# A change to a kernel

A Trainium2 kernel in raw Bass. Each change is traced through the code before it is run; then its result is given, and at the end why.

## The inputs

From the reference program:

~~~python
D_MODEL = 1024
BATCH = 1
SEQ = 256
DEPTH = 1
CTX_LEN = 256
GRID_W = 64
EPS = 1e-6
HG_HEADS = 4
HG_DK = 128
HG_DV = 128
HG_KDIM = HG_HEADS * HG_DK
HG_WIDTH = HG_HEADS * HG_DV
CHUNK = 32
HY_WIDTH = 512
HY_SHORT = 3
HY_EMB = 33
HY_FILTER_HIDDEN = 64
HY_FILTER_SCALE = 0.05
HY_DECAY_TARGET = 1e-2
HY_FAST_PCT = 0.3
HY_SLOW_PCT = 1.5
SPLIT_POINTS = (HG_KDIM, 2 * HG_KDIM, 3 * HG_KDIM, 3 * HG_KDIM + HG_WIDTH,
                3 * HG_KDIM + 2 * HG_WIDTH, 3 * HG_KDIM + 2 * HG_WIDTH + 3 * HY_WIDTH)
IN_WIDTH = 3 * HG_KDIM + 2 * HG_WIDTH + 3 * HY_WIDTH + 2 * D_MODEL
N_GROUPS = 4
EXPERTS_PER_GROUP = 8
TOP_K = 2
D_EXPERT = 512
F32 = jnp.float32
DEPTH_2 = 2
N_RET_HEADS = 4
RET_HEAD_DIM = 128
N_GLA_HEADS = 4
GLA_KEY_DIM = 64
GLA_VAL_DIM = 128
GLA_GATE_RANK = 16
GLA_GATE_NORM = 16.0
D_FF = 4 * D_MODEL
CHUNK_2 = 64
ROPE_BASE = 10000.0
LN2 = 0.6931471805599453
RET_W = N_RET_HEADS * RET_HEAD_DIM
GLA_K = N_GLA_HEADS * GLA_KEY_DIM
MIX_W = RET_W + GLA_V
def setup_inputs(seed=0):
    out = dict(first_inputs(seed))
    for name, value in second_inputs(seed + 1).items():
        if name != "x":
            out[name + "_2"] = value
    return out
def setup_inputs(seed=0):
    import zlib
    import numpy as np
    out = dict(_drawn_inputs(seed))
    spreads = {}
    factors = {'ctx': 8.0,
     'c_ctx': 8.0,
     'ada_b': 3.046,
     'norm1_g': 3.208,
     'hgrn_lb': 4.907,
     'hgrn_norm_g': 6.71,
     'hy_conv_b': 8.0,
     'hy_filt_b1': 3.816,
     'hy_filt_freq1': 5.273,
     'hy_filt_freq2': 6.138,
     'moe_router_g_b': 28.287,
     'moe_router_e_b': 24.729,
     'norm1_g_2': 4.085,
     'gla_gate_b_2': 3.722,
     'gla_norm_g_2': 8.0,
     'norm2_g_2': 4.344,
     'final_g_2': 2.712,
     'norm2_g': 2.979}
    for name, (base, spread) in spreads.items():
        noise = np.random.default_rng([zlib.crc32(name.encode()), seed]).standard_normal(out[name].shape)
        drawn = base * np.exp(spread * noise) if base else spread * noise
        out[name] = jnp.asarray(drawn.astype(out[name].dtype))
    for name, factor in factors.items():
        out[name] = (out[name] * factor).astype(out[name].dtype)
    return out
~~~

## The kernel

This version passes the check below. Parts that the changes do not touch are left out, as marked.

~~~python
from contextlib import ExitStack
import numpy as np
import concourse.bass as bass
from concourse import mybir
F32 = mybir.dt.float32
F32R = mybir.dt.float32r
BF16 = mybir.dt.bfloat16
I32 = mybir.dt.int32
ALU = mybir.AluOpType
ACT = mybir.ActivationFunctionType
AX = mybir.AxisListType
P = 128
D = 1024
KT = D // P
L = 256
# ... lines 16 to 34 left out
RING = 4
MRING = 8
# ... lines 37 to 40 left out
VOFF = {}
_n = 0
for _name, _w in VEC:
    VOFF[_name] = (_n, _n + _w)
    _n += _w
NVEC = _n
# ... lines 47 to 59 left out
        return np.concatenate([np.sin(a), np.cos(a)], axis=-1)
# ... lines 61 to 118 left out
def build(nc, T, out):
    ctx = ExitStack()
    with ctx:
        def sb(name, shape, dt=F32):
            return ctx.enter_context(nc.sbuf_tensor(name, shape, dt))
        sems = {}
        def S(name):
            if name not in sems:
                sems[name] = ctx.enter_context(nc.semaphore(name))
            return sems[name]
        base = sb("base", [P, 2 * P + 2 * L + 16])
        vecs = sb("vecs", [P, NVEC])
# ... lines 131 to 133 left out
        mod = sb("mod", [P, 3, 48, 2])
        gsc = sb("gsc", [P, 3, 2, KT, 2])
        RS = sb("RS", [P, 2 * L])
        lbc = sb("lbc", [P, 40])
# ... lines 138 to 143 stand in the diff
                return once.enter_context(nc.sbuf_tensor(name, shape, dt))
            ring = [shared(f"ring{s}", [P, KT * 512]) for s in range(RING)]
            X = shared("X", [P, KT, 2 * L])
# ... lines 147 to 156 left out
        full = [ctx.enter_context(nc.semaphore(f"full{s}")) for s in range(MRING)]
        used = S("ring_used")
        out_sem = S("out_stored")
        def vec(name, a=0, n=1):
            lo = VOFF[name][0] + a
            return vecs[:, lo:lo + n]
        def A(off, n):
            assert off + n <= AR, (off, n)
            return ar[:, off:off + n]
        def AR3(off, a, b):
# ... lines 167 to 173 stand in the diff
        L1 = MLP0 + 32
# ... lines 175 to 185 stand in the diff
            return w[bass.ds(a, n), :].rearrange("(k p) n -> p k n", p=P)
        def slot(n):
            return ring[n % RING][:, :]
        def arrived(n):
            return 16 * (n // RING + 1) - (0 if n < MOE else 16 * (NMOE // RING - NMOE // MRING))
        def low(n):
            return ring_r[n % RING][:, :]
        def as_cols(n, w=512, slot=slot):
            return slot(n)[:, 0:KT * w].rearrange("p (k n) -> p k n", k=KT)
        def as_rows(n, slot=slot):
# ... lines 196 to 218 left out
        def _(sp):
            def load(n, src, dst, loop=None):
                if n in (L0, L0 + 2):
                    sp.wait_ge(used, freed(n + 1))
                elif loop is not None or n >= RING:
                    sp.wait_ge(used, (0 if loop is None else loop) + (n - RING + 1))
                sp.dma_start(dst, src).then_inc(full[n % RING], 16)
            for n in range(RING):
                load(n, cols(T["ada_w"], n * 512, 512), as_cols(n))
# ... lines 228 to 234 stand in the diff
            load(MERGE, rows(T["w_proj_a"], 0, 512), as_rows(MERGE))
            load(MERGE + 1, rows(T["w_proj_b"], 0, 512), as_rows(MERGE + 1))
# ... lines 237 to 239 left out
            def expert(c, name, e):
                if c < RING:
                    sp.wait_ge(used, MOE + c - RING + 1)
# ... lines 243 to 246 left out
                elif c >= MRING:
                    sp.wait_ge(used, MOE + c - MRING + 1)
                k = 4 if name == "moe_w_down" else KT
                sp.dma_start(eslot(c).rearrange("p (k n) -> p k n", k=k), T[name][e].rearrange("(p k) n -> p k n", p=P))\
                    .then_inc(full[c % MRING], 16)
# ... lines 252 to 264 left out
            with sp.If(more > 0):
                sp.wait_ge(used, MOE + NMOE)
# ... lines 267 to 367 left out
        RS1 = A(23968, L)
# ... lines 369 to 388 left out
        ROWT = [b2t[:, 2688:2944], b2t[:, 2944:3200]]
# ... lines 390 to 396 stand in the diff
        third_w = [[A3(18848, 2, L), A3(19360, 2, L)], [X[:, 0:2, L:2 * L], X[:, 2:4, L:2 * L]]]
        fourth_w = [[A3(19872, 2, L), A3(20384, 2, L)], [X[:, 4:6, L:2 * L], X[:, 6:8, L:2 * L]]]
# ... lines 399 to 424 left out
        Hh = AR3(18848, KT, 512)
# ... lines 426 to 432 stand in the diff
            return KT - 4 if call == 5 else KT - 2
# ... lines 434 to 441 left out
        def phase_end(eng, name, wait=True):
# ... lines 443 to 452 left out
        def _(pe):
            pend = [0]
            tiles = [0]
            def mm(o, l, r, start=True, stop=True, inc=None):
# ... lines 457 to 459 left out
                elif pend[0]:
                    ins.then_inc(used, pend[0])
# ... lines 462 to 499 left out
            def ada(n, g, bank, v=0, V=1, ncols=512, turns=0, blk=1, release=True):
                o = ps[bank]
                chunk_in(n, turns)
                if v == 0:
                    pe.wait_ge(S("ada_out"), g + 1)
                for k in range(KT):
                    q, w = 32 * (k % 4), 14 + 16 * k - 2 * v
                    mm(o[q:q + 32, 0:ncols], silc[blk][:, w:w + 32], as_cols(n, ncols)[:, k, :], v == 0 and k < 4, v == V - 1 and k >= 4,
                       inc="ada_rows" if v == V - 1 and k == KT - 1 else None)
                if release:
                    chunk_used()
            def ada_turn(g, bank, row, V=1, ncols=512):
                pe.wait_ge(S("ada_rows_out"), g + 1)
                m = ncols // P
                for t in range(m):
                    mm(ps[bank][:, 2 * V * t:2 * V * (t + 1)], mrow[row][:, t * P:(t + 1) * P], fold[:, 0:2 * V],
                       inc="ada_turned" if t == m - 1 else None)
# ... lines 517 to 611 left out
            for d in range(2):
# ... lines 613 to 620 left out
                for hh in range(2):
# ... lines 622 to 630 stand in the diff
                    for h in range(HG_H):
# ... lines 632 to 671 left out
# ... lines 672 to 678 stand in the diff
            def spectrum_half(f):
                if f:
                    pe.wait_ge(S("y_spec"), 1)
                for part in range(2):
# ... lines 683 to 689 stand in the diff
# ... lines 690 to 694 left out
# ... lines 695 to 718 stand in the diff
# ... lines 719 to 734 left out
            pe.drain().then_inc(used, 1)
            pe.drain().then_inc(used, 1)
# ... lines 737 to 896 left out
            for l, first, mlp in ((0, L0, MLP0), (1, L1, MLP1)):
                W = 2 * L if l == 0 else L
                for j in range(7):
# ... lines 900 to 934 left out
# ... lines 935 to 941 stand in the diff
# ... lines 942 to 1105 left out
                def mlp_pair(i):
                    n = mlp
                    turns = i * (32 if l == 0 else 16)
                    for u in range(2):
                        j = i * 2 + u
                        opening = (i, u) == (0, 0)
                        def hid(nt, k):
                            c = slice(nt * P, (nt + 1) * P)
                            mm3(ps[nt][:, 0:W], (W1h_cols[:, k, c], as_cols(n, slot=low)[:, k, c]), (Hh[:, k, 0:W], Hl[:, k, 0:W]),
                                k == 0, k == KT - 1, "hid_mm" if k == KT - 1 else None)
# ... lines 1116 to 1122 stand in the diff
                            w1 = (W1h_cols, as_cols(n, slot=low))
# ... lines 1124 to 1151 left out
                        for nt, ks in [(t, (0, 1, 2)) for t in range(3)] + [(t, (3,)) for t in range(3)] + [(t, (0, 1, 2, 3)) for t in range(3, KT)]:
# ... lines 1153 to 1157 left out
                            for k in ks:
                                mm3(ps[MLP_BANK[nt % 4]][:, 0:W], (W2h_rows[:, k, c], as_rows(n, slot=low)[:, k, c]), (HAh[:, k, 0:W], HAl[:, k, 0:W]),
                                    k == 0, k == 3, "mlp_mm" if k == 3 else None)
# ... lines 1161 to 1170 stand in the diff
                flush()
# ... lines 1172 to 1178 left out
        def _(act):
# ... lines 1180 to 1183 left out
            def link(ins):
                own[0] += 1
                ins.then_inc(S("act_own"), 1)
                act.wait_ge(S("act_own"), own[0])
# ... lines 1188 to 1214 left out
            def ada_rows(g, bank, row, ncols=512):
                act.wait_ge(S("ada_rows"), g + 1)
                A_(mrow[row][:, 0:ncols], ps[bank][:, 0:ncols], ACT.Copy).then_inc(S("ada_rows_out"), 1)
# ... lines 1218 to 1272 left out
            for j, c in enumerate(WIN_ORDER[:8]):
# ... lines 1274 to 1287 left out
                if c in (1, 2):
                    d = c - 1
                    tables()
                    act.wait_ge(S("tile_free"), tiles[0])
# ... lines 1292 to 1299 stand in the diff
                if c == 5:
                    scan_exps(1)
            phase_end(act, "projected")
            for d in range(2):
                for j in range(4):
                    act.wait_ge(S("turned"), 4 * d + j + 1)
                    o = (KDN, KEN)[j // 2][:, (j % 2) * 4:(j % 2) * 4 + 4, :]
                    A_(o, ps[j][:, :].rearrange("p (a b) -> p a b", a=4), ACT.Copy).then_inc(S("turned_out"), 1)
# ... lines 1308 to 1326 left out
            for tb in range(2):
                act.wait_ge(S("tokens_passed"), tb + 1)
                A_(UN[:, tb, :], ps[4 + tb][:, :], ACT.Copy).then_inc(S("un_ready"), 1)
            def merge_high(m):
                act.wait_ge(full[(MERGE + m) % RING], arrived(MERGE + m))
                for a in range(2):
                    A_(MERGEh[m][a], slot(MERGE + m)[:, 2048 * a:2048 * (a + 1)], ACT.Copy).then_inc(S("high_copied"), 1)
            gate_tiles(10, 2)
            merge_high(0)
            gate_tiles(12, 2)
# ... lines 1337 to 1343 stand in the diff
            tables()
# ... lines 1345 to 1350 left out
            for i, b in enumerate(TURNED):
                act.wait_ge(S("tokens_passed"), 2 + i + 1)
                A_(by_blocks(HB[:, 0, b // 2, :], b % 2), ps[b][:, :].rearrange("t (p k) -> t k p", k=KT), ACT.Copy).then_inc(S("h_natural"), 1)
            for tb in range(TB):
                act.wait_ge(S("h_rest"), 3 + tb)
                A_(HB[:, 1, tb, :], HN[:, tb, :], ACT.Copy).then_inc(S("h_natural"), 1)
            act.wait_ge(S("b2_in"), 16)
            for k in range(KT):
                square(k, L, CSQ, X[:, :, L:2 * L]).then_inc(S("squares"), 1)
# ... lines 1360 to 1363 left out
            def gathered_out(e):
                act.wait_ge(S("gathered"), e + 1)
                A_(HGs[e % 2], ps[4 + e % 2][:, :].rearrange("p (a b) -> p a b", a=KT), ACT.Copy).then_inc(S("hg_ready"), 1)
# ... lines 1367 to 1370 left out
            def expert_pair(p):
                for u in range(2):
                    act.wait_ge(S("gate_up"), 2 * p + u + 1)
                    A_(SILs[u], ps[6 + u][:, :].rearrange("p (a b) -> p a b", a=FT)[:, :, CAP:2 * CAP], ACT.Silu).then_inc(S("silu"), 1)
# ... lines 1375 to 1378 left out
                for nb in range(2):
                    act.wait_ge(S("down"), 2 * p + nb + 1)
                    A_(YSh[:, nb * 512:(nb + 1) * 512], ps[6 + nb][:, :], ACT.Copy, scale=WSL).then_inc(S("ys_high"), 1)
# ... lines 1382 to 1391 left out
            gathered_out(2)
# ... lines 1393 to 1398 stand in the diff
            with act.If(more > 0):
                with act.Fori(0, more) as q:
                    with act.Fori(0, NX) as e:
                        g = q * NX + e
                        act.wait_ge(S("gathered"), NX + g + 1)
                        A_(HG, ps[4][:, :], ACT.Copy).then_inc(S("over_gather_out"), 1)
                        act.wait_ge(S("gate_up"), NX + g + 1)
                        A_(SIL, ps[5][:, 0:256].rearrange("p (a b) -> p a b", a=FT), ACT.Silu).then_inc(S("silu"), 1)
# ... lines 1407 to 1409 left out
                        A_(YS[0:CAP, 512:1024], ps[7][0:CAP, :], ACT.Copy).then_inc(S("over_out"), 1)
            act.wait_ge(S("experts_done"), 1)
            for nb in range(2):
                for tb in range(TB):
                    A_(NAT[:, tb, nb * 512:(nb + 1) * 512], ps[2 * tb + nb][:, :], ACT.Copy).then_inc(S("h_natural"), 1)
# ... lines 1415 to 1425 left out
            for i, (k, side) in enumerate(REST):
                shift(1, 0, k, side, Hh)
                if i == 6:
                    act.wait_ge(S("tokens_passed"), 10 + KT)
                    link(A_(RS1, ps[5][:, 0:L], ACT.Ln, bias=vec("eps")))
# ... lines 1431 to 1436 stand in the diff
                def head_exps(h):
# ... lines 1438 to 1440 left out
                    A_(q, q, ACT.Exp).then_inc(S("r_exp"), 1)
# ... lines 1442 to 1450 stand in the diff
                            take(RK[:, nt, :], o[:, :])
# ... lines 1452 to 1461 left out
                        elif j == 6:
# ... lines 1463 to 1468 stand in the diff
                            head_exps(h)
# ... lines 1470 to 1472 left out
                def keys_out(h):
                    act.wait_ge(S("rk_turned"), l * RT_H + h + 1)
                    A_(RKN[h % 2], ps[4][:, 0:2 * P].rearrange("p (a b) -> p a b", a=2), ACT.Copy).then_inc(S("rk_out"), 1)
                def state_out(h):
                    act.wait_ge(S("r_state"), l * RT_H + h + 1)
                    A_(RST[h % 2], ps[4][:, L:2 * L].rearrange("p (a b) -> p a b", a=2), ACT.Copy).then_inc(S("r_state_out"), 1)
# ... lines 1479 to 1489 left out
                def gate_soft(d):
# ... lines 1491 to 1493 left out
                    A_(GLg[d], GLg[d], ACT.Ln, bias=vec("one")).then_inc(S("g_soft"), 1)
# ... lines 1495 to 1545 left out
                def high_w1(n):
                    for a in range(2):
                        s = slice(2048 * a, 2048 * (a + 1))
                        A_(W1h[:, s], slot(n)[:, s], ACT.Copy).then_inc(S("w_high"), 1)
                for a in range(2):
                    A_(YTh[:, 4 * a:4 * a + 4, 0:W], YT[:, 4 * a:4 * a + 4, 0:W], ACT.Copy).then_inc(S("high_copied"), 1)
                n = (MLP0, MLP1)[l]
                act.wait_ge(full[n % RING], arrived(n))
                high_w1(n)
                for k in range(KT):
                    act.wait_ge(S("w_out_added"), 8 * l + k + 1)
                    square(k, W).then_inc(S("squares"), 1)
                    if l and k == 3:
                        act.wait_ge(full[(MLP1 + 1) % RING], arrived(MLP1 + 1))
                        A_(W2h, slot(MLP1 + 1), ACT.Copy).then_inc(S("w_high"), 1)
# ... lines 1561 to 1563 left out
                def mlp_pair(i):
                    for u in range(2):
                        if not (isinstance(i, int) and u == 0):
                            n, turns, chunks, back = mlp_chunks(l, u, 0, i)
                            act.wait_ge(full[n % RING], arrived(n) + turns)
                            act.wait_ge(used, n - back + 1 + chunks)
                            high_w1(n)
                        if not (l and isinstance(i, int) and u == 0):
                            n, turns, chunks, back = mlp_chunks(l, u, 1, i)
                            act.wait_ge(full[n % RING], arrived(n) + turns)
                            act.wait_ge(used, n - back + 1 + chunks)
                            A_(W2h, slot(n), ACT.Copy).then_inc(S("w_high"), 1)
                        for nt in range(4):
# ... lines 1577 to 1579 left out
                            act.wait_ge(S("hid_relu"), n)
# ... lines 1581 to 1589 stand in the diff
                tables()
                for k in range(KT):
                    act.wait_ge(S("mlp_bank_free"), 66 * l + 2 + 56 + k + 1)
                    square(k, W).then_inc(S("squares"), 1)
                    if l == 0 and 1 <= k <= 4:
                        c, a = (k - 1) // 2, (k - 1) % 2
                        n = L1 + 2 * c
                        if a == 0:
                            act.wait_ge(full[n % RING], arrived(n))
                        if k == 1:
                            act.wait_ge(used, MLP0 + 28 + 1)
                        A_(NEXTh[k - 1], slot(n)[:, 2048 * a:2048 * (a + 1)], ACT.Copy).then_inc(S("high_copied"), 1)
# ... lines 1602 to 1605 left out
        def _(pool):
            G = nc.gpsimd
            def bring(dst, src, sem):
                pool.dma_start(dst, src).then_inc(S(sem), 16)
# ... lines 1610 to 1626 left out
            bring(A3(0, KT, L), tall(T["pos"]), "x_in")
            bring(X[:, :, L:2 * L], tall(T["ctx"]), "x_in")
            add_squares(0, 2 * L)
# ... lines 1630 to 1635 stand in the diff
            phase_end(pool, "hyena")
            bring(X[:, :, L:2 * L], tall(T["ctx_2"]), "b2_in")
            bring(mtab, T["moe"], "tables_in")
# ... lines 1639 to 1646 left out
            pool.wait_ge(full[L0 % RING], arrived(L0))
            pool.wait_ge(used, freed(L0 + 1))
            G.tensor_copy(low(L0 + 1), slot(L0)).then_inc(S("pool_ready"), 1)
            pool.wait_ge(S("pool_ready"), 2)
            G.tensor_tensor(low(L0), slot(L0), low(L0 + 1).bitcast(F32), ALU.subtract).then_inc(full[(L0 + 1) % RING], 16)
# ... lines 1652 to 1662 stand in the diff
# ... lines 1663 to 1669 left out
# ... lines 1670 to 1680 stand in the diff
# ... lines 1681 to 1685 left out
                def low_w1(i, u, halves=range(2)):
                    n = mlp_chunks(l, u, 0, i)[0]
                    for a in halves:
                        s = slice(2048 * a, 2048 * (a + 1))
                        pool.wait_ge(S("w_high"), 24 * l + (i * 2 + u) * 3 + a + 1)
                        G.tensor_tensor(low(n)[:, s], slot(n)[:, s], W1h[:, s].bitcast(F32), ALU.subtract).then_inc(S("w1_split"), 1)
                pool.wait_ge(S("y_ready"), 10 * l + KT + 2)
# ... lines 1693 to 1700 stand in the diff
                        if not (isinstance(i, int) and u == 0):
# ... lines 1702 to 1713 left out
        def _(dve):
# ... lines 1715 to 1717 left out
            def link(ins):
                own[0] += 1
                ins.then_inc(S("dve_own"), 1)
                dve.wait_ge(S("dve_own"), own[0])
            def bc(ap, shape):
                return ap.broadcast_to(shape)
            def take_chunk(b, g, bank, c0, V=1, ncols=512):
                dve.wait_ge(S("ada_turned"), g + 1)
                m = ncols // P
                lo = VOFF["ada_b" if b == 0 else "ada_b2"][0] + (48 if b == 2 else 0)
                V_ = V * m
                nc.vector.tensor_tensor(mod[:, b, bass.ds(c0, V_), :].rearrange("p (v t) s -> p v t s", v=V),
                                        ps[bank][:, 0:2 * V_].rearrange("p (t v s) -> p v t s", t=m, v=V),
                                        bc(vecs[:, bass.ds(c0 + lo, V_)].rearrange("p (v t) -> p v t", v=V).unsqueeze(3), [P, V, m, 2]), ALU.add)\
                    .then_inc(S("ada_out"), 1)
            def gains(b, ws=(0, 1)):
                for w in ws:
                    g = vec(("n1", "n1_2", "n1_2")[b] if w == 0 else ("n2", "n2_2", "n2_2")[b], 8 if b == 2 else 0, 8)
                    link(V.scalar_tensor_tensor(gsc[:, b, w], mod[:, b, 24 * w + 8:24 * w + 16, :], 1.0,
                                                bc(g.unsqueeze(2), [P, KT, 2]), ALU.add, ALU.mult))
# ... lines 1738 to 1866 left out
            def convolve(i):
                link(V.tensor_scalar(CV[:, i, :], HYt[:, i, :], vec("conv_w", 12 + i), vec("conv_b", i), ALU.mult, ALU.add))
                link(V.scalar_tensor_tensor(CV[:, i, 1:L], HYt[:, i, 0:L - 1], vec("conv_w", i), CV[:, i, 1:L], ALU.mult, ALU.add))
# ... lines 1870 to 1877 stand in the diff
# ... lines 1878 to 1900 left out
            def merge_low(m, a):
                c = slice(2048 * a, 2048 * (a + 1))
                dve.wait_ge(S("high_copied"), 2 + 2 * m + a + 1)
# ... lines 1904 to 1931 left out
            for nt in range(KT):
# ... lines 1933 to 1938 left out
                V.tensor_tensor(MIXl[:, nt, :], MIX[:, nt, :], MIXh[:, nt, :].bitcast(F32), ALU.subtract).then_inc(S("merged"), 1)
# ... lines 1940 to 1949 stand in the diff
            for t in range(KT):
                dve.wait_ge(S("out_mm"), t + 1)
                V.scalar_tensor_tensor(X[:, t, 0:L], ps[4 + t % 2][:, 0:L], mod[:, 0, 16 + t, 0:1], X[:, t, 0:L],
# ... lines 1953 to 1960 left out
            for i, b in enumerate(TURNED):
                dve.wait_ge(S("h_natural"), i + 1)
                V.tensor_tensor(by_blocks(HN[:, b // 2, :], b % 2), ps[b][:, :].rearrange("t (p k) -> t k p", k=KT),
                                by_blocks(HB[:, 0, b // 2, :], b % 2), ALU.subtract).then_inc(S("h_rest"), 1)
# ... lines 1965 to 2087 left out
                        V.tensor_copy(SWT[0:CAP, :], ps[4][0:CAP, 0:L]).then_inc(S("over_weights"), 1)
# ... lines 2089 to 2095 stand in the diff
                dve.wait_ge(used, n + 1 - RING + 1)
                link(V.tensor_copy(low(n + 1)[:, 0:c], slot(n)[:, 0:c]))
                V.tensor_tensor(low(n)[:, 0:c], slot(n)[:, 0:c], low(n + 1)[:, 0:c].bitcast(F32), ALU.subtract)\
                    .then_inc(full[(n + 1) % RING], 16)
# ... lines 2100 to 2112 left out
            for i in range(len(REST) + 1):
# ... lines 2114 to 2117 left out
                if i:
                    k, side = REST[i - 1]
                    half = low_half(1, 0, k, side)
                    if side == 0:
# ... lines 2122 to 2128 stand in the diff
                first = (L0, L1)[l]
                if l:
# ... lines 2131 to 2138 stand in the diff
                        i = V.tensor_tensor(ROT[:, 2 * a:2 * a + 2, :], bc(RSIN.unsqueeze(1), [P, 2, L]),
                                            ps[4 + 2 * m + a][:, :].rearrange("p (a b) -> p a b", a=2), ALU.mult)
                    link(i)
# ... lines 2142 to 2155 stand in the diff
                phase_end(dve, f"l{l}_in")
                def head_prep(h):
# ... lines 2158 to 2167 left out
                    V.tensor_tensor(q, q, bc(RQ[:, h, 0:L].unsqueeze(1), [P, 2, L]), ALU.mult).then_inc(S("r_prep"), 1)
# ... lines 2169 to 2264 left out
                def add(t, o, gate):
                    for s in range(W // L):
                        i = V.scalar_tensor_tensor(X[:, t, s * L:(s + 1) * L], o[:, s * L:(s + 1) * L], mod[:, 1 + l, gate + t, s:s + 1],
                                                   X[:, t, s * L:(s + 1) * L], ALU.mult, ALU.add)
                    return i
                n = first + 17
# ... lines 2271 to 2277 stand in the diff
                V.tensor_tensor(low(n), slot(n), WOh.bitcast(F32), ALU.subtract).then_inc(S("y_ready"), 1)
# ... lines 2279 to 2296 left out
                def mlp_pair(i):
                    for u in range(2):
                        closing = isinstance(i, int) and (i, u) == (3, 1)
                        dotted = l == 0 and not (isinstance(i, int) and (i, u) == (0, 0))
                        if dotted:
                            dve.wait_ge(S("silu_c"), 2)
# ... lines 2303 to 2306 left out
                        if dotted:
                            dve.wait_ge(S("hid_out"), (i * 2 + u) * 4 + 4)
                            dots(i, u, range(4, 6))
                        for t in range(KT):
# ... lines 2311 to 2321 stand in the diff
                def dots(i, u, blocks):
                    n0, turns = MLP0 + 4 * u + 1, i * 32
                    for q in blocks:
                        n = n0 + q // 3
# ... lines 2326 to 2332 stand in the diff
                        d.then_inc(S("dots"), 1)
                mlp_pair(0)
                with dve.Fori(1, 3) as i:
# ... lines 2336 to 2343 stand in the diff
                    next_low(0)
                    phase_end(dve, "l0_mlp")
            dve.wait_ge(S("rms_ready"), ncall + 1)
            for k in range(KT):
                V.scalar_tensor_tensor(X[:, k, 0:L], X[:, k, 0:L], vec("fin2", k), RS[:, 0:L], ALU.mult, ALU.mult).then_inc(S("finished"), 1)
            phase_end(dve, "l1_mlp")
_OUTS = [((1, L, D), "float32")]
def kernel(**inputs):
# ... lines 2352 to 2358 stand in the diff
    for name in ("ada_w", "w_in", "w_proj_a", "w_proj_b", "w_out", "hy_filt_w1", "hy_filt_w2", "hy_filt_w3"):
        arrays[name] = I[name][0]
    for name in ("moe_w_gate", "moe_w_up", "moe_w_down"):
        a = I[name]
        arrays[name] = a.reshape(NX, *a.shape[3:])
    for name in ("ada_w_2", "w_in_2", "w_out_2", "w_mlp1_2", "w_mlp2_2"):
# ... lines 2365 to 2370 stand in the diff
    gup = np.zeros((LAYERS, 2, 2 * RANK, GL_H * GL_K), np.float32)
    gup[:, 0, 0:RANK] = I["gla_gate_up_2"][:, 0]
# ... lines 2373 to 2393 left out
    T = {}
# ... lines 2395 to 2397 left out
        T[name] = nc.dram_tensor("in_" + name, a.shape, mybir.dt.from_np(a.dtype), kind="ExternalInput").ap()
# ... lines 2399 to 2402 left out
~~~

## The check

Each version is built for the chip and then run in the instruction-level simulator with its race detector on. The run must end, and the outputs must be finite and agree with the reference within bounds. A version can fail by a data race, a semaphore race, a deadlock, NaN or inf, wrong values, a read of memory that it has not written, or a refusal by the build. The simulator fills memory that was never written with NaN and refuses most reads of bytes that still belong to an earlier tile. The race detector takes semaphore waits and drains, with what follows from them, as order. Queue order serves between TensorE's matmuls and transposes, except in the row-tile case below; on another engine it does not order a compute instruction's write after an earlier compute instruction's read, whatever the distance. It also counts as data races, when nothing orders them, two engines on one PSUM bank and 32-partition quadrant, reads included; two matmuls from different row tiles of one tiling mode into one bank and quadrant; and two Pool instructions in which different Q7 cores both read or both write the same 16 partitions, the cores being counted from each operand's start partition. A wait on an engine's compute instruction covers its earlier compute instructions. Most reads of SBUF or PSUM bytes last written under another tensor's name are refused, padding included.

## Change 1, to the kernel above

~~~diff
--- before.py
+++ after.py
@@ -138,6 +138,7 @@
         npass = sb("npass", [1, 8], I32)
         mrow = [sb("mod_rows", [P, 512])[:, :], RS[:, :]]
         et = sb("chunk_decay", [P, 64])
+        CSIL = sb("silu_rows", [P, 2 * D])[:, :].rearrange("p (a d) -> p a d", a=2)
         AR = 25600
         with ExitStack() as once:
             def shared(name, shape, dt=F32):
@@ -167,7 +168,7 @@
             return ar_r[:, off:off + a * b].rearrange("p (a b) -> p a b", a=a)
         def A3(off, a, b):
             return A(off, a * b).rearrange("p (a b) -> p a b", a=a)
-        ADA1, WIN, MERGE, MOE = 0, 4, 36, 40
+        ADA1, WIN, MERGE, MOE = 0, 4, 28, 32
         NMOE = 3 * NX
         L0 = MOE + NMOE
         MLP0 = L0 + 18
@@ -175,11 +176,11 @@
         MLP1 = L1 + 18
         END = MLP1 + 16
         WIN_ORDER = [1, 0, 3, 2, 4, 5, 6, 7, 8, 9, 10, 11]
-        BEHIND = [[], [0, 1], [2, 3], [4, 5], [6, 7], [8, 9], [10, 11], [12, 13, 14]]
+        BEHIND = [[], [0, 1], [2, 3], [4, 5], [6, 7], [], [], []]
         ADA_COLS = 384
         def win(j):
-            return WIN + j + sum(len(b) for b in BEHIND[:j]) if j < 8 else WIN + (23, 24, 27, 30)[j - 8]
-        GATE_ADA = [WIN + 25, WIN + 26, WIN + 28, WIN + 29, WIN + 31]
+            return WIN + j + sum(len(b) for b in BEHIND[:j]) if j < 8 else WIN + (16, 17, 19, 22)[j - 8]
+        GATE_ADA = [WIN + 18, WIN + 20, WIN + 21, WIN + 23]
         def cols(w, a, n):
             return w[:, bass.ds(a, n)].rearrange("(k p) n -> p k n", p=P)
         def rows(w, a, n):
@@ -228,7 +229,7 @@
             for j in range(12):
                 n = win(j)
                 load(n, cols(T["w_in"], WIN_ORDER[j] * 512, 512), as_cols(n))
-                for i in BEHIND[j] if j < 8 else ([], [15, 16], [17, 18], [19])[j - 8]:
+                for i in BEHIND[j] if j < 8 else ([], [8], [9, 10], [11])[j - 8]:
                     n += 1
                     src = cols(T["ada_w"], (4 + i) * 512, 512) if i < 8 else cols(T["ada_w_2"][0], (i - 8) * 512, 512)
                     load(n, src, as_cols(n))
@@ -390,7 +391,7 @@
         COLT = b2t[:, 3200:3204]
         gmask = A(18564, 256).bitcast(I32).rearrange("p (a b) -> p a b", a=2)
         lgam = A(18820, 24)
-        ROT = A3(23968, 4, L)
+        ROT, DOT = A3(23968, 4, L), A(23968, D)
         def halves(flat):
             return flat.rearrange("p (a b) -> p a b", a=2)
         first_w, second_w = [A3(22944, 2, L), A3(23456, 2, L)], [halves(mrow[0]), halves(RS[:, :])]
@@ -426,7 +427,13 @@
         W1h, W2h = ar_r[:, 4096:8192], ar_r[:, 8192:12288]
         NEXTh = [W1h[:, 0:2048], W1h[:, 2048:4096], ar_r[:, 12288:14336], ar_r[:, 22944:24992]]
         MLP_BANK = (4, 5, 2, 3)
-        CSIL, CPROD = A3(12288, 2, D), A3(22944, 2, D)
+        CPROD = A3(22944, 2, D)
+        BLOCKS, LENT = 32, 16
+        BLOCK_PAIRS = [A3(o, 2, D) for o in (6144, 10240)]
+        def block_slot(q):
+            return BLOCK_PAIRS[(q // 2) % 2 if q < LENT else 1][:, q % 2, :]
+        def block_arrived(q):
+            return 32 + 16 * (q // 4) if q < LENT else 32 + 16 * (LENT // 4 + (q - LENT) // 2)
         W1h_cols, W2h_rows = W1h.rearrange("p (k n) -> p k n", k=KT), W2h.rearrange("p (k n) -> p k n", k=4)
         TURNED = (0, 2, 1, 3)
         def blocks_added(call):
@@ -622,9 +629,7 @@
                     for j in range(4):
                         tr(ps[2 + hh][:, j * P:(j + 1) * P], KX[d][:, j, hh * P:(hh + 1) * P], "turned" if j == 3 else None)
                 if d == 0:
-                    ada_turn(5, 7, 1, 7)
                     pe.wait_ge(S("qm_ready"), 2)
-                    pe.wait_ge(S("ada_out"), 2 + 6)
                 else:
                     pe.wait_ge(S("tile_free"), tiles[0])
                 for tb in range(2):
@@ -672,7 +677,7 @@
                 chunk_used()
             flush()
             phase_end(pe, "scan_b")
-            ada(GATE_ADA[0], 6, 6, 0, 5)
+            ada(GATE_ADA[0], 5, 6, 0, 4)
             pe.wait_ge(S("o_squares"), 1)
             for b in range(2):
                 mm(ps[4 + b], ones, OSQ[:, 2 * b:2 * b + 2, :], inc="o_sum" if b else None)
@@ -683,7 +688,6 @@
                     for tb in range(2):
                         ft = f + 2 * part
                         mm(ps[4 + part], HFW[:, tb, ft * P:(ft + 1) * P], UN[:, tb, :], tb == 0, tb == 1, "u_spec" if part and tb else None)
-            ada(GATE_ADA[1], 6, 6, 1, 5)
             for nt in range(2):
                 gate_tile(10, nt)
             pe.wait_ge(S("o_inverse"), 1)
@@ -695,24 +699,24 @@
             for nt in range(2, 4):
                 gate_tile(10, nt)
             chunk_used()
-            ada(GATE_ADA[2], 6, 6, 2, 5)
+            ada(GATE_ADA[1], 5, 6, 1, 4)
             pe.wait_ge(S("un_ready"), 2)
             spectrum_half(0)
-            ada(GATE_ADA[3], 6, 6, 3, 5)
+            ada(GATE_ADA[2], 5, 6, 2, 4)
             for nt in range(2):
                 gate_tile(11, nt)
             spectrum_half(1)
             for nt in range(2, 4):
                 gate_tile(11, nt)
             chunk_used()
-            ada(GATE_ADA[4], 6, 6, 4, 5)
+            ada(GATE_ADA[3], 5, 6, 3, 4)
             flush()
             pe.wait_ge(S("y_spec"), 2)
             for c in range(HYT):
                 for ft in range(4):
                     mm(ps[4 + c // 2][:, (c % 2) * L:(c % 2) * L + L], YF[:, ft, c * P:(c + 1) * P], HINV[:, ft, :], ft == 0, ft == 3,
                        "y_time" if (c, ft) == (3, 3) else None)
-            ada_turn(6, 6, 0, 5)
+            ada_turn(5, 6, 0, 4)
             def merge(nt, side):
                 c = slice(nt * P, (nt + 1) * P)
                 wl = as_rows(MERGE + side, slot=low)
@@ -935,7 +939,7 @@
                     chunk_used(2)
                     if j == 2:
                         flush()
-                        pe.wait_ge(S("b2_in"), 16 * (4 + 2 * l))
+                        pe.wait_ge(S("b2_in"), 16 * (4 + l))
                         pe.wait_ge(S("tile_free"), tiles[0] - 4)
                         if l == 0:
                             pe.wait_ge(S("rms_ready"), 5)
@@ -1116,7 +1120,7 @@
                         early = opening and l == 0
                         if early:
                             for a in range(2):
-                                ada(n + 1 + a, 7, 7, a, 2, ADA_COLS, release=False)
+                                ada(n + 1 + a, 6, 7, a, 2, ADA_COLS, release=False)
                         if opening or l == 0:
                             pe.wait_ge(S("w1_split"), 16 * l + 2 * j + 2)
                         if opening:
@@ -1161,10 +1165,10 @@
                             if (nt, ks[-1]) == (KT - 1, 3):
                                 chunk_used()
                             if l == 0 and not early and (nt, ks[-1]) == (3, 3):
-                                pe.wait_ge(S("dots"), 6 * j)
+                                pe.wait_ge(S("dots"), BLOCKS + 6 * j)
                                 chunk_used(2)
                             if (l, j, nt) == (0, 0, 3):
-                                ada_turn(7, 7, 0, 2, ADA_COLS)
+                                ada_turn(6, 7, 0, 2, ADA_COLS)
                         n += 1
                 for i in range(4):
                     mlp_pair(i)
@@ -1292,8 +1296,6 @@
                     gate_log(d)
                 if j == 4:
                     ada_rows(4, 6, 0)
-                if j == 7:
-                    ada_rows(5, 7, 1)
                 if c == 4:
                     tables()
                     scan_exps(0)
@@ -1337,7 +1339,7 @@
             act.wait_ge(S("y_spec"), 2)
             merge_high(1)
             gate_tiles(14, 2)
-            ada_rows(6, 6, 0)
+            ada_rows(5, 6, 0)
             merge_high(2)
             phase_end(act, "hyena")
             merge_high(3)
@@ -1393,6 +1395,10 @@
             gathered_out(3)
             for p in range(NP - 1):
                 expert_pair(p)
+                if p == 2:
+                    for s in range(2):
+                        act.wait_ge(S(f"blocks_in{s}"), 16)
+                    A_(CSIL, CSIL, ACT.Silu).then_inc(S("silu_c"), 1)
             act.wait_ge(S("passes_known"), 1)
             more = act.value_load(npass[0:1, 0:1])
             expert_pair(NP - 1)
@@ -1431,6 +1437,7 @@
                     A_(RS1, RS1, ACT.Exp, scale=-0.5).then_inc(S("rms_ready"), 1)
             for l in range(LAYERS):
                 W = 2 * L if l == 0 else L
+                first = (L0, L1)[l]
                 if l:
                     mean_root(5, 2 * L)
                     shifted(2, 0, (0, 1), Hh)
@@ -1442,9 +1449,18 @@
                 lg = lgam[:, 0:8]
                 link(A_(lg, vec("decay", l * 8, 8), ACT.Exp))
                 A_(lg, lg, ACT.Ln, scale=-1.0, bias=vec("one")).then_inc(S("lgam"), 1)
+                def chunk_high(j):
+                    n = first + 2 * j
+                    act.wait_ge(full[n % RING], arrived(n))
+                    act.wait_ge(used, n + 1 - RING + 1)
+                    A_(low(n + 1), slot(n), ACT.Copy).then_inc(S("high_copied"), 1)
+                if l == 0:
+                    chunk_high(1)
                 for j in range(8):
                     for nt in range(1 if j == 7 else 4):
                         o = tile()
+                        if l == 0 and nt == 0 and j in (5, 6):
+                            act.wait_ge(S("dots"), (LENT, BLOCKS)[j - 5])
                         if j == 0:
                             take(RQ[:, nt, 0:W], o[:, 0:W], scale=float(P) ** -0.5)
                         elif j == 1:
@@ -1463,6 +1479,8 @@
                             take(YT[:, 4 + nt, 0:W], o[:, 0:W], ACT.Silu)
                         else:
                             take(DT[0:32, :], o[0:32, :])
+                        if l == 0 and nt == 1 and 1 <= j < 6:
+                            chunk_high(j + 1)
                     if j == 6:
                         tables()
                         for h in range(2 + 2 * l):
@@ -1581,9 +1599,7 @@
                             A_(HAh[:, nt, 0:W], HA[:, nt, 0:W], ACT.Square)
                             A_(HA[:, nt, 0:W], HA[:, nt, 0:W], ACT.Square).then_inc(S("hid_square"), 1)
                         if l == 0 and isinstance(i, int) and u == 0:
-                            ada_rows(7, 7, 0, ADA_COLS)
-                            act.wait_ge(S("b2_in"), 16 * 5)
-                            A_(CSIL, CSIL, ACT.Silu).then_inc(S("silu_c"), 1)
+                            ada_rows(6, 7, 0, ADA_COLS)
                 mlp_pair(0)
                 with act.Fori(1, 4) as i:
                     mlp_pair(i)
@@ -1630,6 +1646,8 @@
             phase_end(pool, "filters")
             pool.wait_ge(S("ada_turned"), 5)
             bring(hmask, T["hg_mask"].rearrange("p (a b) -> p a b", a=2), "x_in")
+            for s in range(2):
+                bring(CSIL[:, s, :], T["c_all_2"][:, s * D:(s + 1) * D], f"blocks_in{s}")
             phase_end(pool, "projected")
             phase_end(pool, "scan_b")
             bring(A(15360, 2048), T["hy"][:, 0:2048], "tables_in")
@@ -1652,11 +1670,22 @@
             phase_end(pool, "experts")
             bring(b2t, T["b2"], "b2_in")
             bring(gmask, T["b2_mask"].rearrange("p (a b) -> p a b", a=2), "b2_in")
+            def bring_pair(i):
+                if i >= 2:
+                    pool.wait_ge(S("dots"), 2 * (i - 1))
+                bring(BLOCK_PAIRS[i % 2], T["ada_t"][2 * i * P:2 * (i + 1) * P, :].rearrange("(b p) d -> p b d", p=P), f"blocks_in{i % 2}")
+            def bring_block(q):
+                pool.wait_ge(S("dots"), max(LENT, q - 1))
+                bring(block_slot(q), T["ada_t"][q * P:(q + 1) * P, :], f"blocks_in{q % 2}")
             for l in range(LAYERS):
                 bring(GUP[0:32, :, :], T["gup"][l].rearrange("d r n -> r d n"), "b2_in")
                 if l:
                     phase_end(pool, "l0_mlp")
                     pool.wait_ge(S("tile_done"), 48 + 29 + 8)
+                else:
+                    pool.wait_ge(S("silu_c"), 2)
+                    for i in range(2):
+                        bring_pair(i)
                 W = 2 * L if l == 0 else L
                 def head_args(h):
                     w, q = WD_RQD[l][h]
@@ -1670,11 +1699,16 @@
                     G.tensor_scalar(q[:, 0, :], ROWT[0], lf, None, ALU.mult)
                     G.tensor_scalar(q[:, 1, :], ROWT[1], lb_, None, ALU.mult).then_inc(S("r_arg"), 1)
                 pool.wait_ge(S("lgam"), l + 1)
-                pool.wait_ge(S("b2_in"), 16 * (4 + 2 * l))
+                pool.wait_ge(S("b2_in"), 16 * (4 + l))
                 head_args(0)
                 pool.wait_ge(S("h_split"), 16 * (l + 1))
                 for h in range(1, 2 + 2 * l):
                     head_args(h)
+                if l == 0:
+                    for i in range(2, LENT // 2):
+                        bring_pair(i)
+                    for q in range(LENT, BLOCKS):
+                        bring_block(q)
                 phase_end(pool, f"l{l}_in")
                 for h in range(2 + 2 * l, RT_H):
                     head_args(h)
@@ -1693,8 +1727,6 @@
                 low_w1(0, 0, range(2 - l))
                 add_squares(4 + 2 * l, W)
                 phase_end(pool, f"l{l}_out")
-                if l == 0:
-                    bring(CSIL, T["c_all_2"].rearrange("p (a d) -> p a d", a=2), "b2_in")
                 def mlp_pair(i):
                     for u in range(2):
                         j = i * 2 + u
@@ -1870,8 +1902,6 @@
                 link(V.scalar_tensor_tensor(CV[:, i, 0:L - 1], HYt[:, i, 1:L], vec("conv_w", 24 + i), CV[:, i, 0:L - 1], ALU.mult, ALU.add))
             dve.wait_ge(S("x_in"), 16 * 4)
             for d in range(2):
-                if d == 0:
-                    take_chunk(1, 5, 7, 0, 7)
                 for tb in range(2):
                     dve.wait_ge(S("scores"), 2 * d + tb + 1)
                     V.copy_predicated(SC[d][:, tb * 4:tb * 4 + 4, :], bc(hmask[:, d, :].unsqueeze(1), [P, 4, P]),
@@ -1940,10 +1970,10 @@
                 if nt == 4:
                     merge_low(2, 1)
             merge_low(3, 0)
-            take_chunk(1, 6, 6, 28, 5)
-            dve.wait_ge(S("ada_out"), 2 + 7)
+            take_chunk(1, 5, 6, 0, 4)
+            dve.wait_ge(S("ada_out"), 2 + 6)
             gains(0, (1,))
-            gains(1)
+            gains(1, (0,))
             V.tensor_tensor(gsc[:, 1, 0, :, 0], gsc[:, 1, 0, :, 0], vec("fin", 0, 8), ALU.mult)
             link(V.tensor_tensor(lbc[:, 0:8], vec("fin", 0, 8), vec("fin", 0, 8), ALU.mult))
             V.tensor_scalar(lbc[:, 0:8], lbc[:, 0:8], EPS, None, ALU.add)
@@ -2089,7 +2119,7 @@
             dve.wait_ge(S("experts_done"), 1)
             def next_low(a):
                 s = slice(2048 * a, 2048 * (a + 1))
-                dve.wait_ge(S("high_copied"), 12 + 2 + a + 1)
+                dve.wait_ge(S("high_copied"), 18 + 2 + a + 1)
                 return V.tensor_tensor(low(L1 + 2)[:, s], slot(L1 + 2)[:, s], NEXTh[2 + a].bitcast(F32), ALU.subtract)
             def split_chunk(n, c=KT * 512):
                 dve.wait_ge(full[n % RING], arrived(n))
@@ -2122,7 +2152,8 @@
                         half.then_inc(S("h_split"), 1)
             dve.wait_ge(S("rms_ready"), 5)
             for k in range(KT):
-                V.scalar_tensor_tensor(X[:, k, 0:L], X[:, k, 0:L], vec("fin", k), RS1, ALU.mult, ALU.mult)
+                i = V.scalar_tensor_tensor(X[:, k, 0:L], X[:, k, 0:L], vec("fin", k), RS1, ALU.mult, ALU.mult)
+            link(i)
             ncall = 5
             for l in range(LAYERS):
                 W = 2 * L if l == 0 else L
@@ -2131,8 +2162,27 @@
                     next_low(1).then_inc(full[(L1 + 3) % RING], 16)
                     norm(ncall, 1 + l, 0, (0, 1))
                     ncall += 1
+                def block_dots(a, n):
+                    dve.wait_ge(S("silu_c"), 2)
+                    for q in range(a, a + n):
+                        dve.wait_ge(S(f"blocks_in{(q // 2 if q < LENT else q) % 2}"), block_arrived(q))
+                        for c in range(2):
+                            d = V.scalar_tensor_tensor(DOT, block_slot(q), 1.0, CSIL[:, c, :], ALU.mult, ALU.mult,
+                                                       accum_out=mod[:, 1, 16 + q, c:c + 1])
+                            if c == 0:
+                                link(d)
+                        d.then_inc(S("dots"), 1)
+                        dve.wait_ge(S("dots"), q + 1)
+                def chunk_low(j):
+                    n = first + 2 * j
+                    dve.wait_ge(S("high_copied"), 10 + j)
+                    V.tensor_tensor(low(n), slot(n), low(n + 1).bitcast(F32), ALU.subtract).then_inc(full[(n + 1) % RING], 16)
                 for j in range(1 + l, 5):
-                    split_chunk(first + 2 * j)
+                    if l:
+                        split_chunk(first + 2 * j)
+                        continue
+                    chunk_low(j)
+                    block_dots((0, 5, 11, 17)[j - 1], (5, 6, 6, 5)[j - 1])
                 for m, M in enumerate((RQ, RK)):
                     for a in range(2):
                         dve.wait_ge(S("swapped"), 4 * l + 2 * m + a + 1)
@@ -2142,14 +2192,22 @@
                     link(V.tensor_tensor(M[:, :, 0:L], M[:, :, 0:L], bc(RCOS.unsqueeze(1), [P, 4, L]), ALU.mult))
                     link(V.tensor_tensor(M[:, :, 0:L], M[:, :, 0:L], ROT, ALU.add))
                 for j in range(5, 7):
-                    split_chunk(first + 2 * j)
+                    if l:
+                        split_chunk(first + 2 * j)
+                        continue
+                    chunk_low(j)
+                    block_dots((22, 28)[j - 5], (6, 4)[j - 5])
+                if l == 0:
+                    lo = VOFF["ada_b2"][0] + 16
+                    link(V.tensor_tensor(mod[:, 1, 16:48, :], mod[:, 1, 16:48, :], bc(vecs[:, lo:lo + 32].unsqueeze(2), [P, 32, 2]), ALU.add))
+                    gains(1, (1,))
                 split_chunk(first + 14, KT * 2 * RANK)
                 dve.wait_ge(S("tile_free"), 48 + 29 * l + 12)
                 heads_of = RV.rearrange("p t (h v) -> p (t h) v", h=RT_H)
                 link(V.tensor_reduce(RMU, heads_of, AX.X, ALU.add))
                 V.scalar_tensor_tensor(heads_of, bc(RMU.unsqueeze(2), [P, 4 * RT_H, P]), -1.0 / P, heads_of, ALU.mult, ALU.add)
                 dve.wait_ge(S("lgam"), l + 1)
-                dve.wait_ge(S("b2_in"), 16 * (4 + 2 * l))
+                dve.wait_ge(S("b2_in"), 16 * (4 + l))
                 for k in range(4):
                     i = V.tensor_scalar(lgam[:, 8 + 4 * k:12 + 4 * k], lgam[:, 4 * (k // 2):4 * (k // 2) + 4], COLT[:, k:k + 1], None, ALU.mult)
                 i.then_inc(S("col_arg"), 1)
@@ -2271,7 +2329,7 @@
                 dve.wait_ge(full[n % RING], arrived(n))
                 V.tensor_copy(WOh, slot(n))
                 for a in range(2):
-                    dve.wait_ge(S("high_copied"), 10 + 6 * l + a + 1)
+                    dve.wait_ge(S("high_copied"), 16 + 6 * l + a + 1)
                     i = V.tensor_tensor(YTl[a][:, :, 0:W], YT[:, 4 * a:4 * a + 4, 0:W], YTh[:, 4 * a:4 * a + 4, 0:W].bitcast(F32), ALU.subtract)
                 i.then_inc(S("y_ready"), 1)
                 dve.wait_ge(S("y_ready"), 10 * l + KT + 1)
@@ -2311,11 +2369,11 @@
                             dve.wait_ge(S("mlp_mm"), 64 * l + (i * 2 + u) * 8 + t + 1)
                             add(t, ps[MLP_BANK[t % 4]], 40).then_inc(S("mlp_bank_free"), 1)
                             if l == 0 and not dotted and t == 4:
-                                take_chunk(2, 7, 7, 0, 2, ADA_COLS)
+                                take_chunk(2, 6, 7, 0, 2, ADA_COLS)
                             if l == 0 and closing and t in (2, 3):
                                 a = t - 2
                                 s = slice(2048 * a, 2048 * (a + 1))
-                                dve.wait_ge(S("high_copied"), 12 + a + 1)
+                                dve.wait_ge(S("high_copied"), 18 + a + 1)
                                 i_ = V.tensor_tensor(low(L1)[:, s], slot(L1)[:, s], NEXTh[a].bitcast(F32), ALU.subtract)
                                 if a:
                                     i_.then_inc(full[(L1 + 1) % RING], 16)
@@ -2326,7 +2384,7 @@
                         if q % 3 == 0:
                             dve.wait_ge(full[n % RING], arrived(n) + turns)
                         if q or not (isinstance(i, int) and (i, u) == (0, 1)):
-                            dve.wait_ge(S("dots"), i * 12 + u * 6 + q - 6)
+                            dve.wait_ge(S("dots"), BLOCKS + i * 12 + u * 6 + q - 6)
                         for c in range(2):
                             d = V.scalar_tensor_tensor(CPROD[:, c, :], as_turned(n)[:, q % 3, :], 1.0, CSIL[:, c, :], ALU.mult, ALU.mult,
                                                        accum_out=mod[:, 2, bass.ds(i * 12 + u * 6 + q, 1), c])
@@ -2336,8 +2394,8 @@
                     mlp_pair(i)
                 mlp_pair(3)
                 if l == 0:
-                    dve.wait_ge(S("ada_out"), 2 + 8)
-                    dve.wait_ge(S("dots"), 42)
+                    dve.wait_ge(S("ada_out"), 2 + 7)
+                    dve.wait_ge(S("dots"), BLOCKS + 42)
                     lo = VOFF["ada_b2"][0] + 48
                     link(V.tensor_tensor(mod[:, 2, 6:48, :], mod[:, 2, 6:48, :], bc(vecs[:, lo + 6:lo + 48].unsqueeze(2), [P, 42, 2]), ALU.add))
                     gains(2)
@@ -2352,7 +2410,7 @@
     import concourse.bacc as _bacc
     from concourse.bass_utils import run_bass_kernel_spmd as _run
     I = {k: np.asarray(v) for k, v in inputs.items()}
-    nc = _bacc.Bacc("TRN2", target_bir_lowering=False, num_devices=1)
+    nc = _bacc.Bacc("TRN2", target_bir_lowering=False, num_devices=1, dynamic_dma_scratch_size=8192)
     arrays = dict(tables())
     for name in ("x", "ctx", "ctx_2"):
         arrays[name] = np.ascontiguousarray(I[name][0].T)
@@ -2365,6 +2423,7 @@
         arrays[name] = I[name]
     def spread(v):
         return np.broadcast_to(v.reshape(1, -1), (P, v.size))
+    arrays["ada_t"] = np.ascontiguousarray(I["ada_w_2"][0][:, 2 * D:].T)
     arrays["ada_t_2"] = np.ascontiguousarray(I["ada_w_2"][1].T)
     arrays["c_all_2"] = np.ascontiguousarray(spread(np.concatenate([I["c_2"].reshape(-1), I["c_ctx_2"].reshape(-1)])))
     arrays["wr"] = np.concatenate([I["moe_router_g_w"][0], I["moe_router_e_w"][0].transpose(1, 0, 2).reshape(D, NX)], axis=1)
~~~

### Trace

1. Diff inventory.
- New tensor `silu_rows` (CSIL, 2·1024 fp32). MERGE and MOE become 28 and 32. `BEHIND`, `win`, `GATE_ADA` and the SP loads are renumbered.
- New: `DOT` on ROT's bytes, `BLOCK_PAIRS` at ar 6144 and 10240, `block_slot`, `block_arrived`.
- PE: the old ada group 5 (bank 7, row 1) is gone. The gate group becomes 5 (bank 6, V=4) and the MLP group becomes 6 (bank 7). `dots` waits gain BLOCKS; `b2_in` becomes 16·(4+l).
- ACT: Silu of CSIL at p == 2, `chunk_high`, `dots` waits at j = 5 and 6; two ada_rows calls are renumbered and one is removed.
- Pool: CSIL loads on `blocks_in0/1`, `bring_pair`, `bring_block`; the late CSIL load is removed.
- DVE: `block_dots`, `chunk_low`, bias and `gains(1,(1,))` moved, `high_copied` constants +6, `link` after the final-gain loop.
- Host: `ada_t`, `dynamic_dma_scratch_size=8192`.

2. Chunk numbers. `BEHIND` sums to 8, so win(7) = WIN+7+8 = WIN+15. Then win(8..11) = WIN+16, 17, 19, 22. SP loads [8] after win(9) at WIN+18, [9,10] after win(10) at WIN+20 and 21, and [11] after win(11) at WIN+23. `GATE_ADA` is 18, 20, 21, 23, and MERGE = 4+24 = 28. PE consumes 18, gate tile 10 (19), 20, 21, gate tile 11 (22), 23, in load order. All shifts are by 8, so residues mod RING=4 and MRING=8 stay. It closes.

3. Ada counts. The old code waited for 2+6 after taking group 5, 2+7 after 6 and 2+8 after 7, so the count after group g is g+3. Now 2+6 follows group 5 and 2+7 follows group 6. `take_chunk(1,5,6,0,4)` covers V_=16, mod rows 0..15. PE, ACT and DVE agree on group, bank and V: (5,6,V=4) and (6,7,V=2).

4. Does group 5 overwrite bank 6 before DVE has read group 4? `ada` waits only for `ada_out` ≥ 6, while group 4's take brings 7; the old group 6 waited for 7. The new ada stands after `phase_end(pe, "scan_b")`, and group 4 belongs to the projection. DVE's scan masks and states follow that take on its queue, and PE waits on them. The body of `phase_end` is left out, but nothing printed opens a path.

5. Removed wait `ada_out ≥ 2+6` before the d == 0 scores. Its group 5 read of bank 7 is gone too. Group 4's read of bank 6 precedes the "projected" phase end; `qm_ready` ≥ 2 stays. The bank list of the scores is left out. No failure follows from printed lines.

6. CSIL. Pool loads c into half 0 (`blocks_in0` = 16) and c_ctx into half 1 (`blocks_in1` = 16). ACT waits for both, applies Silu and increments `silu_c`. The old code also waited for 2 with one increment here, so the total is again 2. Pool waits for `silu_c` ≥ 2 before `bring_pair(0)`, so no later DMA can meet ACT's wait for 16. DVE waits for 2 before reading. Writer, name and order are sound.

7. Block semaphores. Pair 0 brings `blocks_in0` to 32, and q=0,1 wait for 32. Pair 2 brings 48, and q=4 waits for 32+16 = 48. Pair 7 brings `blocks_in1` to 16+64 = 80, and q=14 waits for 32+48 = 80. q=16 brings `blocks_in0` to 96, and the wait is 32+64. q=31 is on sem 1: 80+8·16 = 208, and the wait is 32+16·(4+7) = 208. The Trainium skill's DMA page warns about two DMAs in flight on one semaphore: pair i waits for dots ≥ 2(i−1), and block q for dots ≥ q−1, so the previous DMA of that parity has been consumed. No partial counts can mix.

8. Slot reuse. Pair 2 overwrites pair 0 after dots ≥ 2. Block 16 goes to pair 1, half 0 after dots ≥ 16; block 17 to half 1 after 16; block 18 after 17, when block 16 has been read. `dots` sits on the c=1 instruction and c=0 is linked. Closed.

9. Region loans. ACT waits for dots 16 at j=5 and 32 at j=6 before taking results. From q=16 only 10240..12287 is used, so 6144..8191 is free at 16. j=6 writes YT[4..7]; YT's definition is left out, as are other early tenants. Pool brings start after "experts". Nothing printed contradicts the loan.

10. DOT overlaps RS1 at 23968. The final-gain loop reads RS1; its last instruction is now linked before DOT is written. Each dot ends with a wait on `dots`. ROT is written after those waits, and `link` of the add with ROT precedes `block_dots(22,6)`. Both DVE hazards close. ACT's RS1 writes precede `rms_ready` 5.

11. Splits moved to ACT. `chunk_high(j)` waits for full of n and used ≥ n−2, meaning both chunks of pair j−2 are done, then writes low(n+1). For j=1, n=L0+2, that is used ≥ L0. For j=6 at loop j=5, it needs pair 4, whose release rides on pair 5's matmuls. `chunk_low` waits for 10+j: 11 for the first, 16 for the last. It inherits full and used through ACT's increment, then increments full[(n+1)%RING] by 16 as `split_chunk` did.

12. Is there a cycle? PE pair 5 needs `chunk_low(5)`, from `chunk_high(5)` at ACT j=4. DVE reaches it after 22 dots and four swaps, which come from earlier chunks. ACT at j=5 needs 16 dots, already in those 22; it then issues `chunk_high(6)`. DVE does 22..27, `chunk_low(6)`, then 28..31; ACT's j=6 wait for 32 follows. Pool needs lgam (before ACT's chunk_high(1)), GUP, and h_split (before DVE's layer loop), then feeds blocks waiting only on dots. `head_args(1)` precedes the long brings, so ACT's `head_exps` is served. No cycle.

13. Other counters. `high_copied` was 10 after the merges; with 6 more it is 16, YTh makes 18, NEXTh 22. The waits 16+6l+a+1, 18+a+1 and 18+2+a+1 match, and 16+6 = 22 holds for l=1. `b2_in`: ctx_2, b2t, gmask, GUP make 4, the second GUP 5, matching 4+l. MLP dots run from 32 to 74 = BLOCKS+42; PE's BLOCKS+6j at j=1 is 38, the first six.

14. Values. Blocks cover columns 2048.. of `ada_w_2[0]`, into mod rows 16..47. The bias slice at `ada_b2`+16 has length 32. `gains(1,(0,))` reads rows 8..15, already taken; w=1 reads 32..39 after dots and bias. Shapes [P,D] and [P,32,2] agree. The removed take had filled only those rows.

15. Space and DMA. CSIL adds 2048·4 = 8192 B per partition. The Trainium skill's SBUF page gives 16 KiB for descriptor scratch; 8192 leaves that much again, so net growth is 0. The largest new bring has 256 runs of 4 KiB, about 16 per engine. The Trainium skill also warns of too many descriptors on the Pool queue; existing X loads have 1024 runs, 64 per engine, small beside an 8 KiB carveout.

16. Weighing. No printed line gives a fault. The riskiest new access is the DMA into the lent ar regions 6144 and 10240 while layer 0's projections are taken; ACT's waits for dots 16 and 32 close it as far as shown. Residual risk lies in left-out layouts, and in bank order after the removed `ada_out` wait. The forecast is a pass.

Verdict before the run: it passes the check (chance of passing: 77 in 100).

### Result

The version passed the check. It also gave the right result on a Trainium2 chip.

## Why change 1 passed

A near version failed with a data race:

~~~text
RaceCondition: Single-core race (core 0)
WRITE(arena) without proper synchronization with prior op READ(arena) which is DVE instruction #619, but this WRITE is only synchronized with DVE instructions through #609.
Prior Instruction I-14209 : DVE TensorScalarPtr out=[dt.float32@X_set+3584:[[4096, 128], [1, 256]]] in=[dt.float32@X_set+3584:[[4096, 128], [1, 256]], dt.float32@vecs_set+140:[[378, 128], [1, 1]], dt.float32@arena_set+23968:[[25600, 128], [1, 256]]] op0=AluOpType.mult reverse0=False op1=AluOpType.mult reverse1=False apply_transpose=False is_tensor_scalar_addr=False is_scalar_tensor_tensor=True is_tensor_tensor_scan=False negate_second_output=False 
[cut]
~~~

From that version to this one:

~~~diff
--- before.py
+++ after.py
@@ -2153,5 +2153,6 @@
             dve.wait_ge(S("rms_ready"), 5)
             for k in range(KT):
-                V.scalar_tensor_tensor(X[:, k, 0:L], X[:, k, 0:L], vec("fin", k), RS1, ALU.mult, ALU.mult)
+                i = V.scalar_tensor_tensor(X[:, k, 0:L], X[:, k, 0:L], vec("fin", k), RS1, ALU.mult, ALU.mult)
+            link(i)
             ncall = 5
             for l in range(LAYERS):
~~~

The easiest place to break is a reuse of bytes on VectorE. `RS1 = A(23968, L)` and the new `DOT = A(23968, D)` start at the same arena element.

The near version's message names DVE #619 as the prior read. It writes `X_set+3584`, which is 7·512 and so k = 7, and it reads `arena_set+23968`, which is `RS1`. The later write is cut from the message. It is likely the first `block_dots` write to `DOT`. That write was ordered behind DVE instructions only through #609.

The check's rule decides the case: outside TensorE, queue order does not order a compute instruction's write after an earlier compute instruction's read. The waits between the gain loop and the first dot are on `high_copied` (in `chunk_low`), `silu_c` and `blocks_in0`, which ACT and Pool DMAs raise, and none of them covers #619. `chunk_low` increments `full`, but DVE does not wait on it there.

In the kernel before the change, `ROT` lay over `RS1` too. There `split_chunk` held `link(V.tensor_copy(...))`, whose wait covered the gain loop before `ROT` was written. For layer 0 the change moves that copy to ACT, so this wait goes.

The added `i = ...` and `link(i)` make DVE wait for the k = 7 instruction, and a wait on an engine's compute instruction covers its earlier compute instructions. That orders all eight reads before `DOT`.

The trace in hindsight. The forecast was right. Step 10 decided it: it saw that `DOT` overlaps `RS1` and that the last gain instruction "is now linked before DOT is written". Step 16 nevertheless ranked the loads into 6144 and 10240 as the riskiest access, and not this one.

Step 14 is false in "The removed take had filled only those rows": `take_chunk(1, 5, 7, 0, 7)` covered 7·4 = 28 rows, 0 to 27, and the later take covered 28 to 47.

Step 2 is false in "All shifts are by 8". That holds for MERGE, MOE and what follows them, but `win(8)` and `win(9)` move by 7 (23 and 24 to 16 and 17), `win(6)` by 2 and `win(7)` by 4, so not every residue stays. This does no harm, because the loads and their users take the new numbers from `win` and `BEHIND`, and the numbers in `GATE_ADA` match the loads, as step 2 counted.

Steps 4, 5 and 9 rested on left-out lines: the body of `phase_end`, the banks of the scores, and earlier tenants of the lent regions. The pass settles these for the check, and also the space count of step 15. The chip run gave the right result.

To carry over. When a split or copy moves from VectorE to another engine, check which same-engine write-after-read its `link` also ordered, and give any new scratch laid over those bytes a wait on the last reader.
